# A change to a kernel

A Trainium2 kernel in Tile. Each change is traced through the code before it is run; then its result is given, and at the end why.

## The inputs

From the reference program:

~~~python
D_MODEL = 1024
BATCH = 1
SEQ = 1024
DEPTH = 2
GRID_W = 64
CTX_LEN = 256
N_EVEN = (DEPTH + 1) // 2
N_ODD = DEPTH // 2
EPS = 1e-6
ML_HEADS = 4
ML_DK = 64
ML_DV = 128
ML_CHUNK = 64
SC_WIDTH = D_MODEL // 2
CONV_K = 3
HYB_SIZES = (ML_HEADS * ML_DK, ML_HEADS * ML_DK, ML_HEADS * ML_DV, ML_HEADS * ML_DV, 4 * ML_HEADS, SC_WIDTH, SC_WIDTH, SC_WIDTH)
HYB_IN = sum(HYB_SIZES)
HYB_OUT = ML_HEADS * ML_DV + SC_WIDTH
ATT_HEADS = 16
KV_HEADS = 4
HEAD_DIM = 64
ATT_IN = (ATT_HEADS + 2 * KV_HEADS) * HEAD_DIM
Q_BLOCK = 128
ROPE_THETA = 10000.0
MLP_HIDDEN = 4 * D_MODEL
kernel_name = "hybrid_mlstm_conv_gqa_dit_trunk"
_drawn_inputs = setup_inputs
def setup_inputs(seed: int = 0) -> dict:
    key = jax.random.key(seed)
    ks = jax.random.split(key, 20)
    nrm = lambda k, shape, s: jax.random.normal(k, shape, jnp.float32) * s
    d = D_MODEL
    ig_b = nrm(ks[11], (N_EVEN, 2, ML_HEADS), 0.1)
    fg_b = jnp.linspace(3.0, 6.0, ML_HEADS, dtype=jnp.float32)[None, None, :] + nrm(ks[12], (N_EVEN, 2, ML_HEADS), 0.1)
    return {
        "x": nrm(ks[0], (BATCH, SEQ, d), 1.0),
        "c": nrm(ks[1], (BATCH, d), 1.0),
        "ctx": nrm(ks[2], (BATCH, CTX_LEN, d), 1.0),
        "c_ctx": nrm(ks[3], (d,), 1.0),
        "ada_w": nrm(ks[4], (DEPTH, d, 6 * d), d ** -0.5),
        "ada_b": nrm(ks[5], (DEPTH, 6 * d), 0.02),
        "norm1_g": 1.0 + nrm(ks[6], (DEPTH, d), 0.05),
        "norm2_g": 1.0 + nrm(ks[7], (DEPTH, d), 0.05),
        "mlp_w1": nrm(ks[8], (DEPTH, d, MLP_HIDDEN), d ** -0.5),
        "mlp_w2": nrm(ks[9], (DEPTH, MLP_HIDDEN, d), MLP_HIDDEN ** -0.5),
        "hyb_w_in": nrm(ks[10], (N_EVEN, d, HYB_IN), d ** -0.5),
        "hyb_gate_b": jnp.stack([ig_b, fg_b], axis=2).reshape(N_EVEN, 4 * ML_HEADS),
        "mlstm_norm_g": 1.0 + nrm(ks[13], (N_EVEN, ML_HEADS * ML_DV), 0.05),
        "conv_w": nrm(ks[14], (N_EVEN, CONV_K, SC_WIDTH), CONV_K ** -0.5),
        "hyb_w_out": nrm(ks[15], (N_EVEN, HYB_OUT, d), HYB_OUT ** -0.5),
        "att_w_in": nrm(ks[16], (N_ODD, d, ATT_IN), d ** -0.5),
        "q_norm_g": 1.0 + nrm(ks[17], (N_ODD, HEAD_DIM), 0.05),
        "k_norm_g": 1.0 + nrm(ks[18], (N_ODD, HEAD_DIM), 0.05),
        "att_w_out": nrm(ks[19], (N_ODD, ATT_HEADS * HEAD_DIM, d), (ATT_HEADS * HEAD_DIM) ** -0.5),
    }
def setup_inputs(seed=0):
    import zlib
    import numpy as np
    out = dict(_drawn_inputs(seed))
    spreads = {}
    factors = {'mlstm_norm_g': 6.503, 'q_norm_g': 8.0, 'k_norm_g': 8.0}
    for name, (base, spread) in spreads.items():
        noise = np.random.default_rng([zlib.crc32(name.encode()), seed]).standard_normal(out[name].shape)
        drawn = base * np.exp(spread * noise) if base else spread * noise
        out[name] = __import__('jax').numpy.asarray(drawn.astype(out[name].dtype))
    for name, factor in factors.items():
        out[name] = (out[name] * factor).astype(out[name].dtype)
    return out
~~~

## The kernel

This version passes the check below. Parts that the changes do not touch are left out, as marked.

~~~python
from contextlib import ExitStack
from functools import partial
import numpy as np
import concourse.bass as bass
import concourse.tile as tile
from concourse import mybir
from concourse.masks import make_identity
from concourse._compat import with_exitstack
F32 = mybir.dt.float32
F32R = mybir.dt.float32r
AF = mybir.ActivationFunctionType
ALU = mybir.AluOpType
AX = mybir.AxisListType
PSUM = bass.MemoryType.PSUM
DRAM = bass.MemoryType.DRAM
P = 128
D = 1024
SEQ = 1024
CTX = 256
KT = D // P
TBS = [(0, 512), (512, 512), (1024, 256)]
EPS = 1e-6
NEG = -1.0e30
HIDDEN = 4096
KEYS = SEQ + CTX
NTT = KEYS // P
def rope_tables():
    half = 32
# ... lines 29 to 38 left out
def trunk(ctx, tc, a, out):
    nc = tc.nc
    sp, act, dve, pool, pe = nc.sync, nc.scalar, nc.vector, nc.gpsimd, nc.tensor
    def opened(name, bufs=1, space=None, side=None):
        kw = {"space": space} if space is not None else {}
        if side is not None:
            kw["side"] = side
        return tc.tile_pool(name=name, bufs=bufs, reuse_waits="tile", **kw)
    const = ctx.enter_context(opened("const"))
    act_pool = ctx.enter_context(opened("act", 4))
    raw_pool = ctx.enter_context(opened("raw", 3))
    hl_pool = ctx.enter_context(opened("hl", 8))
    wctx = ExitStack()
    ctx.callback(wctx.close)
    hc_pool = wctx.enter_context(opened("hc", 2))
    dram = ctx.enter_context(opened("dram", 1, DRAM))
# ... lines 55 to 57 left out
    def psum():
        return ps_pool.tile([P, 512], F32, name="ps", tag="ps")
    ident = const.tile([P, P], F32, name="ident")
    make_identity(nc, ident)
    ones_f = const.tile([P, P], F32, name="ones_f")
# ... lines 63 to 71 left out
    def split(hi, lo, src, hi_eng=None, lo_eng=None):
        (hi_eng or act.copy)(out=hi, in_=src)
        (lo_eng or pool).tensor_tensor(out=lo, in0=src, in1=hi.bitcast(F32), op=ALU.subtract)
    def load_raw(src, shape):
        r = raw_pool.tile([P] + shape, F32, name="raw", tag="raw")
        sp.dma_start(out=r, in_=src)
        return r
    def load_split(src, shape, lo_eng=None, r=None):
        r = r or load_raw(src, shape)
        hi = hl_pool.tile([P] + shape, F32R, name="whi", tag="hl")
        lo = hl_pool.tile([P] + shape, F32R, name="wlo", tag="hl")
        split(hi, lo, r, lo_eng=lo_eng)
        return hi, lo
    def kt_view(w, c0, n):
        return w[:, c0:c0 + n].rearrange("(kt p) c -> p kt c", p=P)
# ... lines 87 to 91 left out
    sp.dma_start(out=rows1[0:8, :], in_=vec_rows(a["c"][0]))
    sp.dma_start(out=rows1[8:16, :], in_=vec_rows(a["c_ctx"]))
    sp.dma_start(out=rows1[16:64, :], in_=vec_rows(a["ada_b"][0]))
    sp.dma_start(out=rows1[64:72, :], in_=vec_rows(a["norm1_g"][0]))
    sp.dma_start(out=rows1[72:80, :], in_=vec_rows(a["norm1_g"][1]))
    sp.dma_start(out=rows1[80:88, :], in_=vec_rows(a["norm2_g"][0]))
    sp.dma_start(out=rows1[88:96, :], in_=vec_rows(a["norm2_g"][1]))
    sp.dma_start(out=rows1[96:108, :], in_=a["conv_w"][0].rearrange("k (r p) -> (k r) p", p=P))
    rows2 = pre_pool.tile([48, P], F32, name="rows2")
    sp.dma_start(out=rows2, in_=vec_rows(a["ada_b"][1]))
# ... lines 102 to 117 left out
    n1g = [cols[:, 48:56], cols[:, 56:64]]
    n2g = [cols[:, 64:72], cols[:, 72:80]]
    convw = cols[:, 80:92].rearrange("p (k i) -> p k i", k=3)
    pre.close()
    mod = [const.tile([P, 48, 2], F32, name=f"mod{l}") for l in range(2)]
    def ada_chunks(layer, chunks, tiles, rows_of):
        for ch in chunks:
# ... lines 125 to 139 left out
            dve.tensor_tensor(
                out=mod[layer][:, ch * 4:ch * 4 + 4, :],
                in0=tp[:, 0:8].rearrange("p (i w) -> p i w", w=2),
                in1=ada_bias[layer][:, ch * 4:ch * 4 + 4].unsqueeze(2).broadcast_to([P, 4, 2]),
                op=ALU.add,
            )
            yield
    bigs = [act_pool.tile([P, KT, 512], F32, name="ada", tag="act") for _ in range(4)]
    def quarters():
        big = bigs.pop(0)
        for q in range(4):
            yield big[:, q * 2:q * 2 + 2]
# ... lines 152 to 163 stand in the diff
                        accs.append(p.tile([P, 512], F32, name=f"aacc{w}", tag=f"aacc{w}"))
                    for k in range(2):
                        kt = q * 2 + k
                        c = cvec[:, kt, w:w + 1]
                        if kt == 0:
                            dve.tensor_scalar(out=accs[w], in0=r[:, k, :], scalar1=c, scalar2=None, op0=ALU.mult)
                        else:
                            dve.scalar_tensor_tensor(out=accs[w], in0=r[:, k, :], scalar=c, in1=accs[w], op0=ALU.mult, op1=ALU.add)
                yield
            for w in w_of(ch):
                tp = psum()
# ... lines 175 to 180 left out
    def step(it, n=1):
        for _ in range(n):
            if next(it, "end") == "end":
                return
    def norm_cols(layer, which, g):
        t = const.tile([P, 8, 2], F32, name=f"ng{layer}{which}")
        lo = 8 if which == 1 else 32
        n = 1 if (layer, which) == (1, 2) else 2
        dve.scalar_tensor_tensor(
            out=t[:, :, 0:n], in0=mod[layer][:, lo:lo + 8, 0:n], scalar=1.0,
            in1=g.unsqueeze(2).broadcast_to([P, 8, n]), op0=ALU.add, op1=ALU.mult)
        return t
    def new_xT(p, n=3):
        return [p.tile([P, KT, TBS[b][1]], F32, name=f"xT{b}") for b in range(n)]
    xs = ExitStack()
    x_pool = xs.enter_context(opened("x", 1, side="right"))
    xT = new_xT(x_pool)
    def load_x(tt, raw=False):
        src = a["x"][0][tt * P:(tt + 1) * P, :] if tt < 8 else a["ctx"][0][(tt - 8) * P:(tt - 7) * P, :]
        r = raw_pool.tile([P, D], F32, name="xr", tag="raw") if raw else hl_pool.tile([P, D], F32, name="xr", tag="hl")
        sp.dma_start(out=r, in_=src)
        b, off = tt // 4, (tt % 4) * P
        for half in range(2):
            tp = psum()
            for i in range(4):
                kt = half * 4 + i
                pe.transpose(tp[:, i * P:(i + 1) * P], r[:, kt * P:(kt + 1) * P], ident)
            eng = dve.tensor_copy if half else act.copy
            eng(out=xT[b][:, half * 4:half * 4 + 4, off:off + P], in_=tp.rearrange("p (i t) -> p i t", i=4))
    def new_h(b):
        n = TBS[b][1]
        if b < 2:
# ... lines 213 to 232 stand in the diff
        def stat(self):
            p, n = self.p, self.n
            ss = psum()
            pe.matmul(ss[:, 0:n], ones_r, self.hi, start=True, stop=False)
            pe.matmul(ss[:, 0:n], ones_r, self.lo, start=False, stop=True)
            self.rstd = self.keep([P, n], F32, name="rstd")
            act.activation(out=self.rstd, in_=ss[:, 0:n], func=AF.Ln, scale=1.0 / D, bias=eps_t)
            act.activation(out=self.rstd, in_=self.rstd, func=AF.Exp, scale=-0.5)
        def scaled(self, tiles):
            self.xn = [t[:, k, :] for t in tiles for k in range(4)]
            for kt, t in enumerate(self.xn):
                (dve if kt % 2 else pool).tensor_tensor(out=t, in0=self.xt[:, kt, :], in1=self.rstd, op=ALU.mult)
        def modulate(self, h):
            for kt in range(KT):
                hi, lo = h[0][:, kt, :], h[1][:, kt, :]
                ga, sh = self.g[:, kt, 0:1], self.shift[:, kt, 0:1]
                t = self.p.tile([P, self.n], F32, name="t", tag="t", bufs=2)
                if kt % 2:
                    dve.tensor_scalar(out=t, in0=self.xn[kt], scalar1=ga, scalar2=None, op0=ALU.mult)
                    act.activation(out=hi, in_=t, func=AF.Identity, bias=sh)
                    dve.scalar_tensor_tensor(out=lo, in0=t, scalar=sh, in1=hi.bitcast(F32), op0=ALU.add, op1=ALU.subtract)
                else:
                    act.activation(out=t, in_=self.xn[kt], func=AF.Identity, scale=ga, bias=sh)
                    split(hi, lo, t, lo_eng=dve)
        def apply(self):
# ... lines 258 to 264 stand in the diff
                    act.activation(out=hi[:, kt, :], in_=t, func=AF.Identity, bias=sh)
                    dve.scalar_tensor_tensor(out=lo[:, kt, :], in0=t, scalar=sh, in1=hi[:, kt, :].bitcast(F32), op0=ALU.add, op1=ALU.subtract)
                else:
                    pool.tensor_tensor(out=t, in0=self.xt[:, kt, :], in1=self.rstd, op=ALU.mult)
                    act.activation(out=t, in_=t, func=AF.Identity, scale=ga, bias=sh)
                    split(hi[:, kt, :], lo[:, kt, :], t, hi_eng=dve.tensor_copy if kt % 4 == 1 else None, lo_eng=dve)
            return hi, lo
    def mm3(ps, whi, wlo, hhi, hlo, start=True, stop=True, goes_on=False):
        pe.matmul(ps, whi, hhi, start=start, stop=False, skip_group_check=goes_on)
        pe.matmul(ps, whi, hlo, start=False, stop=False, skip_group_check=goes_on)
        pe.matmul(ps, wlo, hhi, start=False, stop=stop, skip_group_check=goes_on)
    def proj(ps, w, h, n):
        for kt in range(KT):
            mm3(ps[:, 0:n], w[0][:, kt, :], w[1][:, kt, :], h[0][:, kt, :], h[1][:, kt, :], kt == 0, kt == KT - 1)
    def add_gated(xT, b, m, ps, layer, gate):
        n, w = TBS[b][1], 0 if b < 2 else 1
        dve.scalar_tensor_tensor(
            out=xT[b][:, m, :], in0=ps[:, 0:n], scalar=mod[layer][:, gate * 8 + m, w:w + 1],
            in1=xT[b][:, m, :], op0=ALU.mult, op1=ALU.add)
# ... lines 284 to 286 left out
    nctx = ExitStack()
    np_ = nctx.enter_context(opened("nrm", 1, side="right"))
    s1 = mod[0][:, 0:8, :]
    norms = {}
    conv_w = lambda i: [load_split(kt_view(w_in, c0 + i * P, P), [KT, P], lo_eng=dve if i < 2 else None) for c0 in (2064, 2576, 1552)]
    def start(b, tts, keep=None):
        for tt in tts:
            load_x(tt, tt in (4, 5, 6))
        nb = Norm(np_, xT[b], b, None, s1, keep)
        norms[b] = nb
        for kt in range(KT):
            nb.square(kt, pool if b == 2 and kt % 2 == 0 else dve)
    def run_all(it):
        for _ in it:
# ... lines 301 to 307 left out
    norms[0].scaled([hc_pool.tile([P, 4, 512], F32, name="xn", tag="hc") for _ in range(2)])
    wc = conv_w(0)
    run_all(ada_chunks(0, (1, 3), quarters, np_rows))
    g1 = norms[0].g = norm_cols(0, 1, n1g[0])
# ... lines 312 to 358 left out
        norms[b].g = g1
        h[b] = norms[b].apply()
    def first(b, j):
        if (b, j) == (0, 0):
            normed(2)
            start(1, range(4, 8))
        if (b, j) == (2, 0):
            normed(1)
# ... lines 367 to 384 left out
    def park(b, layer):
        t = dram.tile([P, KT, TBS[b][1]], F32, name=f"park{layer}{b}")
        for q in range(4):
            sp.dma_start(out=t[:, 2 * q:2 * q + 2, :], in_=xT[b][:, 2 * q:2 * q + 2, :])
        return t
    def unpark(back, parked, b):
        for q in range(4):
            sp.dma_start(out=back[b][:, 2 * q:2 * q + 2, :], in_=parked[b][:, 2 * q:2 * q + 2, :])
    parked0 = [park(b, 0) for b in range(3)]
# ... lines 394 to 404 left out
    sp.dma_start(out=gbias, in_=a["hyb_gate_b"][0].unsqueeze(0).broadcast_to([P, 16]))
    mg = gt.tile([P, 512], F32, name="mg")
    sp.dma_start(out=mg, in_=a["mlstm_norm_g"][0].unsqueeze(0).broadcast_to([P, 512]))
    def tok_slice(tt):
        return tt // 4, (tt % 4) * P
    def load_cols(w, c0, n, lo_eng=None):
# ... lines 411 to 413 left out
        for kt in range(KT):
# ... lines 415 to 425 left out
    for half in (1, 0):
# ... lines 427 to 457 left out
        for f, src in ((0, ig_all), (1, fg_all)):
# ... lines 459 to 488 left out
        seq = gp([1, 2, 8, NTT], F32, name="seq")
# ... lines 490 to 534 left out
        sp.dma_start(out=u_d, in_=un)
        sp.dma_start(out=a_d, in_=av)
        yield
        gcp = psum()
        for k, src in enumerate((tg, wv, ev)):
# ... lines 540 to 543 left out
    for half in range(2):
# ... lines 545 to 578 left out
    mT.append(hc_pool.tile([P, 2, 4, 256], F32R, name="mT2", tag="hc"))
# ... lines 580 to 588 left out
        sp.dma_start(out=ub, in_=u_d[r0:r0 + 4, :].unsqueeze(0).broadcast_to([P, 4, P]))
# ... lines 590 to 601 left out
            kw = mw.tile([P, 4, 64], F32, name="kw", tag="kw", bufs=3)
# ... lines 603 to 609 left out
        first = tt not in kept
# ... lines 611 to 645 left out
    def outputs(d, step, ub, aq):
        tt = order[d][step]
        r0 = d * 64 + tt * 4
        first = step == 0
# ... lines 650 to 679 left out
        sp.dma_start(out=gso, in_=gso_d[tt].rearrange("p (h v) -> p h v", h=4))
        dve.tensor_tensor(out=ht, in0=ht, in1=hsum[tt], op=ALU.add)
        sq = mw.tile([P, P], F32, name="sqh", tag="sqh")
# ... lines 683 to 689 left out
    def turn(tt, ht):
# ... lines 691 to 695 left out
        hi, lo = mT[b][:, 0, :, off:off + P], mT[b][:, 1, :, off:off + P]
        split(hi, lo, tv, lo_eng=dve)
    def mlstm_out(b, m, py):
        n, ms = TBS[b][1], slice(m * P, (m + 1) * P)
        for i in range(4):
            mm3(py[:, 0:n], wm[i][0][:, ms], wm[i][1][:, ms], mT[b][:, 0, i, :], mT[b][:, 1, i, :], i == 0, i == 3)
# ... lines 702 to 704 left out
    sc, done, turned = {}, [], []
    nv = len(visits)
    BACK, FILL, NFILL, WHEN = 2, 19, 2, (1, 5)
    held = []
    for n in range(-3, nv + 3 + BACK):
# ... lines 710 to 720 left out
        if len(turned) > BACK or n > nv + 1 and turned:
            turn(*turned.pop(0))
        if done:
            r = done.pop(0)
            if r is not None:
                combine(*r)
                turned.append(r)
        if 0 <= n < nv:
            ub, _, aq, _ = sc.pop(n)
# ... lines 730 to 841 stand in the diff
            if p not in raws:
# ... lines 843 to 849 stand in the diff
                comb(s2, s1, a11, ALU.subtract)
                ss[p] = s1, s2
                v = s2
            elif i == 5:
                v = ss[p][0]
            elif i == 7:
                v = new()
                comb(v, a11, a21, ALU.subtract)
            elif i == 3:
                v = ss.pop(p)[1]
                comb(v, a12, v, ALU.subtract)
# ... lines 861 to 863 left out
        def products(p, i):
            if i in (1, 2, 5):
                bank = psum()
                if i == 1:
                    X[p] = bank
                elif i == 2:
                    Z[p] = bank
                else:
                    Z[p] = bank
# ... lines 873 to 885 stand in the diff
            act.activation(out=c, in_=c, func=AF.Square)
            return c
        def spill(p, i, t):
            sp.dma_start(out=hid_d[p // GROUP][i, :, p % GROUP, :], in_=t)
        def after(p, i):
# ... lines 891 to 897 stand in the diff
                us[p, 5] = copied(Z[p])
            elif i == 7:
                cs[p, 21] = squared(X[p], us.pop((p, 5)))
                spill(p, 2, cs[p, 21])
            elif i == 3:
                cs[p, 11] = squared(Z[p], us.pop((p, 6)))
                spill(p, 1, cs[p, 11])
            else:
# ... lines 906 to 912 stand in the diff
                comb(t2, b22, t1, ALU.subtract)
                spill(p, 6, t2)
                comb(b12, b22, b12, ALU.subtract)
                spill(p, 7, b12)
# ... lines 917 to 923 stand in the diff
        for n in range(LOOK):
            prep(*seq[n])
        late = []
        for n, (p, i) in enumerate(seq):
            if n + LOOK < len(seq):
                prep(*seq[n + LOOK])
            products(p, i)
            if n < len(early):
                late.append((p, i))
                if n + 1 == len(early):
                    begin()
                    for x in late:
                        after(*x)
            else:
# ... lines 938 to 944 stand in the diff
        new = lambda: sp_.tile([P, 512], F32, name="ssum", tag="ssum", bufs=10)
        def load(c):
            raws[c] = [act_pool.tile([P, GROUP, D], F32, name=f"w2{e}", tag="act") for e in "eo"]
            for q in range(GROUP):
                for e in range(2):
                    r0 = (2 * (c * GROUP + q) + e) * P
                    sp.dma_start(out=raws[c][e][:, q, :], in_=w2[r0:r0 + P, :])
        def prep(c, i, q):
# ... lines 953 to 977 left out
        X, Z = [None] * 4, [None] * 4
        GOES = {1: (0, 1), 2: (0, 1), 6: (0, 0), 5: (1, 0), 7: (1, 0), 3: (0, 0), 4: (1, 1)}
        def one(c, i, q, j):
            banks = X if i in (1, 6, 7, 4) else Z
            if q == 0 and FIRST[i]:
                banks[j] = psum()
            w, t, js = ws[c, i, q], ts[c, i, q], slice(j * P, (j + 1) * P)
            mm3(banks[j], w[:, 0, js], w[:, 1, js], t[:, 0], t[:, 1], FIRST[i] and q == 0, q == GROUP - 1, True)
# ... lines 986 to 991 stand in the diff
        for n, (c, i, q) in enumerate(items):
            if n + LOOK < len(items):
                prep(*items[n + LOOK])
            last = c == NPAIR // GROUP - 1
            if not (last and i == 4):
                for j in range(4):
                    one(c, i, q, j)
            elif q == GROUP - 1:
# ... lines 1000 to 1041 stand in the diff
        wv.extend(load_cols(a["att_w_in"][0], 1280, 256))
        for tt in (8, 9, 0, 1, 2, 3):
            pv = psum() if tt % 2 == 0 else pv
            half = pv[:, tt % 2 * 256:tt % 2 * 256 + 256]
            proj_tok(half, wv, h1, tt, 256)
            held.append((tt, half))
            if len(held) == LASTV:
                last()
        wk.extend(load_cols(a["att_w_in"][0], 1024, 256))
        for tt in (8, 9, 0, 1, 2, 3):
# ... lines 1052 to 1062 stand in the diff
    kst = [ap_.tile([P, 4, 2, TBS[b][1]], F32R, name=f"kst{b}") for b in range(3)]
    vst = ap_.tile([P, NTT * 4, 3, 64], F32R, name="vst")
    q_d = dram.tile([16, P, SEQ], F32, name="q_d")
    def score(k, qa_, nm, ps, pe, dve):
        i, qt, c = k // 12, k // 3 % 4, k % 3
        kv, n = i % 16 // 4, TBS[c][1]
        pe.matmul(ps[:, 0:n], qa_[:, qt * P:(qt + 1) * P], kst[c][:, kv, 0, :], start=True, stop=True)
        dve.tensor_reduce(out=nm[:, qt, c:c + 1], in_=ps[:, 0:n], axis=AX.X, op=ALU.max, negate=True)
    with opened("rope", 1, side="right") as rp:
        tab = hc_pool.tile([P, 2, 2, 8, 64], F32, name="tab", tag="hc")
        spill = hc_pool.tile([P, 4, 4, P], F32R, name="spill", tag="hc")
# ... lines 1074 to 1090 left out
        def heads(ps, tt, which):
            gq, rc, rs_ = gains[:, which], tab[:, which, 0], tab[:, which, 1]
            pv = ps[:, 0:256].rearrange("p (h d) -> p h d", h=4)
            if tt % 2:
                room = lambda i: rp.tile([P, 4, 64], F32, name="ef"[i], tag="ef"[i], bufs=2)
            else:
                room = lambda i: spill[:, 2 + i, tt // 2 % 2 * 2:tt // 2 % 2 * 2 + 2].rearrange("p a (b d) -> p (a b) d", b=2).bitcast(F32)
# ... lines 1098 to 1137 left out
        late = []
# ... lines 1139 to 1185 left out
        for keep in (2, 1, 0):
# ... lines 1187 to 1195 left out
        def __init__(self, engine):
            self.engine = engine
# ... lines 1198 to 1204 left out
    with opened("s", 3, PSUM) as scp, opened("st", 3, PSUM) as stp, opened("av", 2, PSUM) as avp, \
            opened("prob", 4, side="right") as bp, opened("sm", 4, side="right") as sm:
        blocks = [(b, hd) for b in range(2) for hd in range(16)]
        nb = len(blocks)
# ... lines 1209 to 1213 left out
            nms[i] = sm.tile([P, 4, 3], F32, name="nm", tag="nm")
# ... lines 1215 to 1234 left out
            pf = bp.tile([P, 512], F32, name="pf", tag="pf", bufs=PF)
            act_.activation(out=pf, in_=st, func=AF.Exp)
            pts[i, kt] = pf
        def part(i, kt):
            pf = pts[i, kt]
# ... lines 1240 to 1253 left out
        def finish(i):
            b, hd = blocks[i]
            if hd % 2 == 0:
                ofs[0] = ofs.get(0) or raw_pool.tile([P, 2, 512], F32, name="of", tag="raw")
            of, av = ofs[0], avs.pop(i)
            hs = slice((hd % 2) * 64, (hd % 2) * 64 + 64)
            act_.copy(out=of[hs, 0], in_=av[0:64])
            act_.activation(out=of[hs, 1], in_=av[64:128], func=AF.Ln)
            if hd % 2:
                act_.activation(out=of[:, 1], in_=of[:, 1], func=AF.Exp, scale=-1.0)
                outs.append((k + WAIT, i, of))
        def keep(i, of):
# ... lines 1266 to 1268 left out
        chunks = [(i, kt) for i in range(nb) for kt in range(NTT)]
# ... lines 1270 to 1272 left out
        PF, WAIT = 5, 3
        early = []
        qa[0], qa[1], nms[0] = ahead[:, 0], ahead[:, 1], nm0
        nms[1] = sm.tile([P, 4, 3], F32, name="nm", tag="nm")
# ... lines 1277 to 1306 left out
    at.close()
    ps_pool = ps_ctx.enter_context(opened("ps2", 8, PSUM))
    w_out = a["att_w_out"][0]
    lctx, rctx, x0ctx, x1ctx = ExitStack(), ExitStack(), ExitStack(), ExitStack()
    tbp = lctx.enter_context(opened("tb", 1))
    raw2 = lctx.enter_context(opened("raw2", 3))
    xT = [x1ctx.enter_context(opened("x1b", 1, side="right")).tile([P, KT, 512], F32, name="xT1")]
    np_ = rctx.enter_context(opened("nrm", 1, side="right"))
    xT.insert(0, x0ctx.enter_context(opened("x0b", 1, side="right")).tile([P, KT, 512], F32, name="xT0"))
    unpark(xT, parked1, 0)
    def att_out(b, m, py):
# ... lines 1318 to 1389 stand in the diff
    xT = new_xT(xctx.enter_context(opened("x3", 1)), 2)
    for b in (1, 0):
        unpark(xT, parked2, b)
    sp_ = sctx.enter_context(opened("fc2w", 1, side="right"))
    def put(b, kts=range(KT)):
        for tk in range(b * 4, b * 4 + 4):
            off = tok_slice(tk)[1]
            o = hl_pool.tile([P, 512], F32, name="part", tag="hl")
            tp = psum()
            for i in range(4):
                pe.transpose(tp[:, i * P:(i + 1) * P], xT[b][:, kts[i], off:off + P], ident)
# ... lines 1401 to 1409 stand in the diff
    fast_fc2(1, xT, sp_, hid_d, then)
    sctx.close()
    xctx.close()
    xs.close()
_INS = ['x', 'c', 'ctx', 'c_ctx', 'ada_w', 'ada_b', 'norm1_g', 'norm2_g', 'mlp_w1', 'mlp_w2', 'hyb_w_in', 'hyb_gate_b',
        'mlstm_norm_g', 'conv_w', 'hyb_w_out', 'att_w_in', 'q_norm_g', 'k_norm_g', 'att_w_out']
_OUTS = [((1, SEQ, D), "float32")]
def kernel(**inputs):
    import concourse.bacc as _bacc
# ... lines 1419 to 1421 left out
    arrays, args = {}, {}
    for name, v in [(n, inputs[n]) for n in _INS] + [("rope_c", cos), ("rope_s", sin)]:
        v = np.ascontiguousarray(v)
        arrays[f"in_{name}_dram"] = v
        args[name] = nc.dram_tensor(f"in_{name}_dram", v.shape, mybir.dt.from_np(v.dtype), kind="ExternalInput").ap()
# ... lines 1427 to 1432 left out
~~~

## The check

Each version is built for the chip and then run in the instruction-level simulator with its race detector on. The run must end, and the outputs must be finite and agree with the reference within bounds. A version can fail by a data race, a semaphore race, a deadlock, NaN or inf, wrong values, a read of memory that it has not written, or a refusal by the build. The simulator fills memory that was never written with NaN and refuses most reads of bytes that still belong to an earlier tile. Tile gives a tile its slot at its first write; tiles of one tag take their slots in the order in which the code first writes them, while other ready work may be reordered; a deadlock over slots is found when the kernel is built.

## Change 1, to the kernel above

~~~diff
--- before.py
+++ after.py
@@ -152,12 +152,12 @@
     def raws():
         while True:
             yield raw_pool.tile([P, 2, 512], F32, name="raw", tag="raw")
-    def ada_steps(p, layer, chunks, both):
+    def ada_steps(p, layer, chunks, both, raw_tile=None):
         w_of = lambda ch: (0, 1) if both(ch) else (0,)
         for ch in chunks:
             accs = []
             for q in range(4):
-                r = p.tile([P, 2, 512], F32, name="araw", tag="araw", bufs=2)
+                r = raw_tile() if raw_tile else p.tile([P, 2, 512], F32, name="araw", tag="araw", bufs=2)
                 sp.dma_start(out=r, in_=a["ada_w"][layer][q * 256:(q + 1) * 256, ch * 512:(ch + 1) * 512].rearrange("(kt p) c -> p kt c", p=P))
                 for w in w_of(ch):
                     if q == 0:
@@ -213,20 +213,21 @@
             return tuple(act_pool.tile([P, KT, n], F32R, name=f"h{b}{s}", tag="act") for s in "hl")
         return tuple(hc_pool.tile([P, KT, n], F32R, name=f"h{b}{s}", tag="hc") for s in "hl")
     class Norm:
-        def __init__(self, p, xt, b, g, shift, keep=None):
-            self.p, self.xt, self.b, self.g, self.shift = p, xt, b, g, shift
+        def __init__(self, p, xt, b, g, shift, keep=None, tbufs=2):
+            self.p, self.xt, self.b, self.g, self.shift, self.tbufs, self.done = p, xt, b, g, shift, tbufs, 0
             self.keep = keep or partial(p.tile, tag="rstd")
             self.n = TBS[b][1]
         def square(self, kt, add=dve):
             p, n = self.p, self.n
-            if kt == 0:
+            self.done += 1
+            if self.done == 1:
                 self.acc = p.tile([P, n], F32, name="acc", tag="acc")
                 act.activation(out=self.acc, in_=self.xt[:, kt, :], func=AF.Square)
             else:
                 sq = p.tile([P, n], F32, name="sq", tag="sq", bufs=2)
                 act.activation(out=sq, in_=self.xt[:, kt, :], func=AF.Square)
                 add.tensor_tensor(out=self.acc, in0=self.acc, in1=sq, op=ALU.add)
-            if kt == KT - 1:
+            if self.done == KT:
                 self.hi = p.tile([P, n], F32R, name="ahi", tag="ahi")
                 self.lo = p.tile([P, n], F32R, name="alo", tag="sq", bufs=2)
                 split(self.hi, self.lo, self.acc, hi_eng=dve.tensor_copy, lo_eng=dve)
@@ -258,7 +259,7 @@
             p, n, w = self.p, self.n, 0 if self.b < 2 else 1
             hi, lo = new_h(self.b)
             for kt in range(KT):
-                t = p.tile([P, n], F32, name="t", tag="t", bufs=2)
+                t = p.tile([P, n], F32, name="t", tag="t", bufs=self.tbufs)
                 ga, sh = self.g[:, kt, w:w + 1], self.shift[:, kt, w:w + 1]
                 if kt % 4 == 3:
                     dve.scalar_tensor_tensor(out=t, in0=self.xt[:, kt, :], scalar=ga, in1=self.rstd, op0=ALU.mult, op1=ALU.mult)
@@ -730,112 +731,23 @@
             done.append(outputs(*visits[n], ub, aq))
     assert not done and not turned
     ml.close()
-    x_pool = xs.enter_context(opened("x", 1, side="right"))
-    xT = new_xT(x_pool)
-    for b in range(3):
-        unpark(xT, parked0, b)
-    g2 = norm_cols(0, 2, n2g[0])
-    def project_out(p, bs, emit, xT, layer, g, h):
-        pend = None
-        for b in bs:
-            nb = Norm(p, xT[b], b, g, mod[layer][:, 24:32, :])
-            for m in range(KT):
-                py = held.pop(0) if held and b == 2 else psum()
-                if b < 2:
-                    emit(b, m, py)
-                add_gated(xT, b, m, py, layer, 2)
-                nb.square(m)
-                if m == WHEN[pend is not None and pend.b == 2] and pend is not None:
-                    pend.stat()
-                    h[pend.b] = pend.apply()
-            pend = nb
-        def finish():
-            pend.stat()
-            h[pend.b] = pend.apply()
-        return finish
-    def mlp(layer, h, xT, fp, head, last, first=lambda: None, extra=lambda: None, close=lambda: None, then=None, close_tail=lambda last: last(), done=lambda b: None):
-        w1, w2 = a["mlp_w1"][layer], a["mlp_w2"][layer]
-        nb, nm = len(h), HIDDEN // P
-        wa, wb, hid = {}, {}, {}
-        def fc1(m, b, quick=False):
-            n = TBS[b][1]
-            pf = psum()
-            proj(pf, wa[m], h[b], n)
-            s = fp.tile([P, n], F32, name="s", tag="s", bufs=2)
-            act.activation(out=s, in_=pf[:, 0:n], func=AF.Relu)
-            (dve if quick else pool).tensor_tensor(out=s, in0=s, in1=s, op=ALU.mult)
-            hid[m, b] = [fp.tile([P, n], F32R, name=f"s{x}", tag=f"s{x}", bufs=5) for x in "hl"]
-            split(*hid[m, b], s, lo_eng=dve)
-        def fc2(ms, b, then=lambda j: None):
-            n = TBS[b][1]
-            s_ = [hid.pop((m, b)) for m in ms]
-            for j in range(KT):
-                js = slice(j * P, (j + 1) * P)
-                py = psum()
-                for m, (shi, slo) in zip(ms, s_):
-                    mm3(py[:, 0:n], wb[m][0][:, js], wb[m][1][:, js], shi, slo, m == ms[0], m == ms[-1])
-                add_gated(xT, b, j, py, layer, 5)
-                then(j)
-        def get1(m, lo_eng=None):
-            wa[m] = load_split(kt_view(w1, m * P, P), [KT, P], lo_eng)
-        def get2(m, lo_eng=None):
-            wb[m] = load_split(w2[m * P:(m + 1) * P, :], [D], lo_eng)
-        get1(0)
-        get1(1)
-        get2(0, dve)
-        get2(1)
-        for b in head:
-            fc1(0, b, b == head[-1])
-            if b == head[0]:
-                first()
-            fc1(1, b, b == head[-1])
-            if b == head[-1]:
-                get1(2, dve)
-                fc1(2, head[0])
-            fc2((0, 1), b)
-        for m in range(2, nm - 1):
-            get2(m)
-            get1(m + 1)
-            for b in range(nb):
-                if (m, b) != (2, head[0]):
-                    fc1(m, b)
-                if m > 2:
-                    fc2((m - 1,), b)
-                if b < 2 or m % 8 == 3:
-                    extra()
-        get2(nm - 1)
-        close()
-        fc1(nm - 1, last[0], True)
-        for i, b in enumerate(last):
-            if i + 1 < nb:
-                fc1(nm - 1, last[i + 1], True)
-            after = then(b) if then else lambda j: None
-            def each(j):
-                after(j)
-                if j == 2 and i:
-                    done(last[i - 1])
-            fc2((nm - 2, nm - 1), b, each)
-        close_tail(partial(done, last[-1]))
     ORDER = (1, 2, 6, 5, 7, 3, 4)
     FIRST = {1: True, 2: True, 5: True, 6: False, 7: False, 3: False, 4: False}
     NPAIR = HIDDEN // P // 2
-    GROUP = 4
+    GROUP, CB, SB, UB = 4, 7, (3, 6), (3, 4)
     def comb(out, a_, b_, op, eng=None):
         (eng or dve).tensor_tensor(out=out, in0=a_, in1=b_, op=op)
     def hl_pair(src, n, lo_eng=None):
         w = hl_pool.tile([P, 2] + n, F32R, name="w", tag="hl")
         split(w[:, 0], w[:, 1], src, lo_eng=lo_eng or dve)
         return w
-    def fast_fc1(layer, tb, wp, raw_pools, hid_d, head, begin=lambda: None, extra=lambda: None):
+    def fast_fc1(layer, tb, wp, raw_tile, hid_d, head, begin=lambda: None, extra=lambda: None):
         w1 = a["mlp_w1"][layer]
         raws, ss, ws, X, Z, us, cs = {}, {}, {}, {}, {}, {}, {}
-        count = [0]
         def load(p):
             raws[p] = []
             for k in range(2):
-                rp = raw_pools[count[0] % len(raw_pools)]
-                count[0] += 1
-                r = rp.tile([P, 4, 256], F32, name="raw", tag="raw")
+                r = raw_tile([P, 4, 256])
                 sp.dma_start(out=r, in_=w1[k * 512:(k + 1) * 512, p * 256:(p + 1) * 256].rearrange("(kt p) c -> p kt c", p=P))
                 raws[p].append(r)
         def prep(p, i):
@@ -843,7 +755,7 @@
                 load(p)
             r0, r1 = raws[p]
             a11, a21, a12, a22 = r0[:, :, 0:P], r0[:, :, P:256], r1[:, :, 0:P], r1[:, :, P:256]
-            new = lambda: wp.tile([P, 4, P], F32, name="ssum", tag="ssum", bufs=4)
+            new = lambda: wp.tile([P, 4, P], F32, name="ssum", tag="ssum", bufs=SB[layer])
             if i == 6:
                 s1, s2 = new(), new()
                 comb(s1, a21, a22, ALU.add)
@@ -873,13 +785,13 @@
             bank = X[p] if i in (1, 6, 7, 4) else Z[p]
             w, t = ws.pop((p, i)), tb[i]
             for kt in range(4):
-                mm3(bank, w[:, 0, kt], w[:, 1, kt], t[:, 0, kt], t[:, 1, kt], FIRST[i] and kt == 0, kt == 3, True)
+                mm3(bank, w[:, 0, kt], w[:, 1, kt], t[0][:, kt], t[1][:, kt], FIRST[i] and kt == 0, kt == 3, True)
         def copied(bank):
-            u = wp.tile([P, 512], F32, name="u", tag="u", bufs=3)
+            u = wp.tile([P, 512], F32, name="u", tag="u", bufs=UB[layer])
             act.copy(out=u, in_=bank)
             return u
-        def squared(bank, add=None):
-            c = wp.tile([P, 512], F32, name="c", tag="c", bufs=9)
+        def squared(bank, add=None, early=False):
+            c = hl_pool.tile([P, 512], F32, name="c", tag="hl") if early else wp.tile([P, 512], F32, name="c", tag="c", bufs=CB)
             if add is not None:
                 comb(c, bank, add, ALU.add)
             act.activation(out=c, in_=bank if add is None else c, func=AF.Relu)
@@ -891,7 +803,7 @@
             if i == 1:
                 us[p, 1] = copied(X[p])
             elif i == 2:
-                cs[p, 12] = squared(Z[p], us.pop((p, 1)))
+                cs[p, 12] = squared(Z[p], us.pop((p, 1)), p < head)
             elif i == 6:
                 us[p, 6] = copied(X[p])
             elif i == 5:
@@ -906,7 +818,7 @@
                 b11, b12, b21 = (cs.pop((p, n)) for n in (11, 12, 21))
                 b22 = squared(X[p])
                 spill(p, 3, b22)
-                new = lambda: wp.tile([P, 512], F32, name="c", tag="c", bufs=9)
+                new = lambda: wp.tile([P, 512], F32, name="c", tag="c", bufs=CB)
                 t1, t2, t4 = new(), new(), new()
                 comb(t1, b12, b11, ALU.subtract)
                 spill(p, 5, t1)
@@ -917,7 +829,7 @@
                 comb(t4, b21, t2, ALU.subtract)
                 spill(p, 4, t4)
         early = [(p, i) for p in range(head) for i in (1, 2)]
-        seq = early + [(p, i) for p in range(head) for i in ORDER[2:]] + [(p, i) for p in range(head, NPAIR) for i in ORDER]
+        seq = early + [(p, 6) for p in range(head)] + [(p, i) for p in range(head) for i in ORDER[3:]] + [(p, i) for p in range(head, NPAIR) for i in ORDER]
         for p in range(head):
             load(p)
         LOOK = 3
@@ -938,7 +850,7 @@
                 after(p, i)
             if i == 4:
                 extra()
-    def fast_fc2(layer, xT, sp_, hid_d, then=lambda b, ks: None):
+    def fast_fc2(layer, xT, sp_, hid_d, then=lambda b, k: None):
         w2 = a["mlp_w2"][layer]
         raws, ss, ws, ts, fetched = {}, {}, {}, {}, {}
         items = [(c, i, q) for c in range(NPAIR // GROUP) for i in ORDER for q in range(GROUP)]
@@ -986,6 +898,8 @@
             if q == GROUP - 1:
                 half, b = GOES[i]
                 add_gated(xT, b, half * 4 + j, banks[j], layer, 5)
+                if c == NPAIR // GROUP - 1 and i in (2, 7, 3, 4):
+                    then(b, half * 4 + j)
         LOOK = 3
         for n in range(LOOK):
             prep(*items[n])
@@ -1000,42 +914,190 @@
                 for j in range(4):
                     for k in range(GROUP):
                         one(c, i, k, j)
-            if last and q == GROUP - 1:
-                if i == 2:
-                    then(1, range(0, 4))
-                elif i == 7:
-                    then(0, range(4, 8))
-                elif i == 3:
-                    then(0, range(0, 4))
-                elif i == 4:
-                    then(1, range(4, 8))
-    h = [None] * 3
-    fctx, nctx, actx = ExitStack(), ExitStack(), ExitStack()
-    fp = fctx.enter_context(opened("mlp", 1, side="right"))
+    class Blocks:
+        def __init__(self, p, g, shift):
+            self.p, self.g, self.shift, self.tb, self.n = p, g, shift, {}, 0
+        def temp(self, p=None):
+            self.n += 1
+            if p is not None and self.n % 3:
+                return p.tile([P, 512], F32, name="t", tag="t", bufs=8)
+            return self.p.tile([P, 512], F32, name="t", tag="t", bufs=4)
+        def scaled(self, nb, kt, p=None):
+            t = self.temp(p)
+            dve.scalar_tensor_tensor(out=t, in0=nb.xt[:, kt, :], scalar=self.g[:, kt, 0:1], in1=nb.rstd, op0=ALU.mult, op1=ALU.mult)
+            return t
+        def moved(self, t, kt):
+            act.activation(out=t, in_=t, func=AF.Identity, bias=self.shift[:, kt, 0:1])
+        def put(self, i, k, t):
+            split(self.tb[i][0][:, k], self.tb[i][1][:, k], t, lo_eng=dve)
+        def pair(self, i, new):
+            t = new([P, 2, 4, 512])
+            self.tb[i] = t[:, 0], t[:, 1]
+        def first(self, nb, new):
+            for i in (1, 2):
+                self.pair(i, new)
+                for k in range(4):
+                    kt = (i - 1) * 4 + k
+                    t = self.scaled(nb, kt)
+                    self.moved(t, kt)
+                    self.put(i, k, t)
+        def second(self, nb, new, new2, room=None):
+            f = lambda ap: ap.bitcast(F32)
+            hi, lo = (f(x) for x in self.tb[1])
+            for i in (6, 5):
+                self.pair(i, new)
+            for i in (7, 3):
+                self.pair(i, new2)
+            late = []
+            def rest(k, t22, t2, t3):
+                comb(t2, t22, t2, ALU.subtract)
+                self.put(5, k, t2)
+                self.put(7, k, t3)
+                self.put(3, k, t22)
+            for k in range(4):
+                t12, t22 = self.scaled(nb, k, room), self.scaled(nb, k + 4, room)
+                self.moved(t12, k)
+                self.moved(t22, k + 4)
+                t3, t2 = t12, self.temp(room)
+                comb(t3, t22, t12, ALU.subtract)
+                comb(t2, t3, hi[:, k], ALU.add)
+                comb(t2, t2, lo[:, k], ALU.add)
+                self.put(6, k, t2)
+                late.append((k, t22, t2, t3))
+                if room is None:
+                    rest(*late.pop())
+            for x in late:
+                rest(*x)
+        def last(self, hi4, lo4, temp):
+            self.tb[4] = hi4, lo4
+            f = lambda ap: ap.bitcast(F32)
+            for k in range(4):
+                t, u = temp(), temp()
+                for o, x in ((t, 0), (u, 1)):
+                    comb(o, f(self.tb[2][x][:, k]), f(self.tb[6][x][:, k]), ALU.subtract)
+                comb(t, t, u, ALU.add)
+                self.put(4, k, t)
+    act_big = lambda shape: act_pool.tile(shape, F32R, name="tb", tag="act")
+    class Later:
+        def tile(self, *args, **kw):
+            return self.p.tile(*args, **kw)
+    class Raws:
+        def __init__(self, pools):
+            self.pools, self.n = pools, 0
+        def __call__(self, shape):
+            self.n += 1
+            return self.pools[self.n % len(self.pools)].tile(shape, F32, name="raw", tag="raw")
+    def x_of(ctx_, b):
+        return ctx_.enter_context(opened(f"x{b}", 1, side="right")).tile([P, KT, TBS[b][1]], F32, name=f"xT{b}")
+    x2ctx, x1ctx, nctx, x0ctx, lctx, actx = (ExitStack() for _ in range(6))
+    g2 = norm_cols(0, 2, n2g[0])
+    shift = mod[0][:, 24:32, :]
+    x2 = x_of(x2ctx, 2)
+    x1 = x_of(x1ctx, 1)
     np_ = nctx.enter_context(opened("nrm", 1, side="right"))
-    fin = project_out(np_, (2, 0, 1), mlstm_out, xT, 0, g2, h)
-    g1 = g2 = ada1 = None
-    norms, h1, parked1 = [None] * 3, [None] * 3, {}
-    def first0():
-        nonlocal ada1
-        fin()
-        nctx.close()
-        ada1 = ada_steps(actx.enter_context(opened("adp", 1, side="right")), 1, range(12), lambda ch: ch < 4)
-    def close0():
-        nonlocal np_, g1, g2
-        step(ada1, 1000)
-        actx.close()
-        g1 = norm_cols(1, 1, n1g[1])
-        g2 = norm_cols(1, 2, n2g[1])
-        np_ = nctx.enter_context(opened("nrm", 1, side="right"))
-    def then0(b):
-        norms[b] = Norm(np_, xT[b], b, g1, mod[1][:, 0:8, :])
-        return norms[b].square
+    xT = [x_of(x0ctx, 0), x1, x2]
+    for b in (2, 0, 1):
+        unpark(xT, parked0, b)
+    nbs = [Norm(np_, xT[b], b, g2, shift, tbufs=4) for b in range(3)]
+    blocks = Blocks(np_, g2, shift)
+    parked2 = {}
+    for b in (2, 0, 1):
+        for m in range(KT):
+            py = held.pop(0) if b == 2 else psum()
+            if b < 2:
+                mlstm_out(b, m, py)
+            add_gated(xT, b, m, py, 0, 2)
+            nbs[b].square(m)
+            if (b, m) == (0, 5):
+                nbs[2].stat()
+                h2 = nbs[2].apply()
+            if (b, m) == (1, 1):
+                nbs[0].stat()
+                blocks.first(nbs[0], act_big)
+                parked2[0] = park(0, 2)
+    nbs[1].stat()
+    x0ctx.close()
+    tbp = lctx.enter_context(opened("tb", 1))
+    blocks.second(nbs[1], act_big, lambda shape: tbp.tile(shape, F32R, name="tb", tag="tb", bufs=2))
+    parked2[1] = park(1, 2)
+    nctx.close()
+    x1ctx.close()
+    raw2 = lctx.enter_context(opened("raw2", 2))
+    raw_tile = Raws((raw_pool, raw2, raw_pool, raw2, raw_pool))
+    ada1 = ada_steps(actx.enter_context(opened("adp", 1, side="right")), 1, range(12), lambda ch: ch < 4, lambda: raw_tile([P, 2, 512]))
+    def ctx_mlp(layer, h, fp, extra):
+        w1, w2 = a["mlp_w1"][layer], a["mlp_w2"][layer]
+        n, nm = CTX, HIDDEN // P
+        wa, wb, hid = {}, {}, {}
+        zero = fp.tile([P, P], F32R, name="zero")
+        act.activation(out=zero, in_=ones_f, func=AF.Copy, scale=0.0)
+        sums = [psum() for _ in range(4)]
+        def get(w, src, shape):
+            r = raw_tile([P] + shape)
+            sp.dma_start(out=r, in_=src)
+            return load_split(None, shape, pool, r)
+        def get1(m):
+            wa[m] = get(w1, kt_view(w1, m * P, P), [KT, P])
+        def get2(m):
+            wb[m] = get(w2, w2[m * P:(m + 1) * P, :], [D])
+        def fc1(m):
+            pf = psum()
+            proj(pf, wa.pop(m), h, n)
+            s = fp.tile([P, n], F32, name="s", tag="s", bufs=2)
+            act.activation(out=s, in_=pf[:, 0:n], func=AF.Relu)
+            act.activation(out=s, in_=s, func=AF.Square)
+            hid[m] = [fp.tile([P, n], F32R, name=f"s{x}", tag=f"s{x}", bufs=4) for x in "hl"]
+            split(*hid[m], s, lo_eng=dve)
+        def fc2(m):
+            shi, slo = hid.pop(m)
+            w = wb.pop(m)
+            for j in range(KT):
+                js = slice(j * P, (j + 1) * P)
+                mm3(sums[j // 2][:, j % 2 * n:(j % 2 + 1) * n], w[0][:, js], w[1][:, js], shi, slo, False, m == nm - 1, True)
+        get1(0)
+        get1(1)
+        for s in sums:
+            pe.matmul(s, zero, h[0][:, 0:2, :].rearrange("p k t -> p (k t)"), start=True, stop=True)
+        for m in range(nm):
+            fc1(m)
+            get2(m)
+            if m:
+                fc2(m - 1)
+            if m + 2 < nm:
+                get1(m + 2)
+            extra(m)
+        fc2(nm - 1)
+        for j in range(KT):
+            add_gated(xT, 2, j, sums[j // 2][:, j % 2 * n:(j % 2 + 1) * n], layer, 5)
+    with opened("ctx", 1, side="right") as fp:
+        ctx_mlp(0, h2, fp, lambda m: step(ada1) if m < 20 else None)
+    hid_d = [dram.tile([8, P, GROUP, 512], F32, name=f"hid0{c}") for c in range(NPAIR // GROUP)]
+    wp = actx.enter_context(opened("fc1w", 1, side="right"))
+    blocks.last(*(hc_pool.tile([P, 4, 512], F32R, name="tb4", tag="hc") for _ in range(2)),
+                lambda: wp.tile([P, 512], F32, name="c", tag="c", bufs=CB))
+    fast_fc1(0, blocks.tb, wp, raw_tile, hid_d, 0, extra=lambda: step(ada1, 3))
+    step(ada1, 1000)
+    actx.close()
+    lctx.close()
+    g1 = norm_cols(1, 1, n1g[1])
+    g2 = norm_cols(1, 2, n2g[1])
+    x3ctx, sctx = ExitStack(), ExitStack()
+    xT = new_xT(x3ctx.enter_context(opened("x3", 1)), 2) + [x2]
+    for b in (1, 0):
+        unpark(xT, parked2, b)
+    sp_ = sctx.enter_context(opened("fc2w", 1, side="right"))
+    np_ = nctx.enter_context(opened("nrm", 1, side="right"))
+    norms = [Norm(np_, xT[b], b, g1, mod[1][:, 0:8, :]) for b in range(3)]
+    h1, parked1 = [None] * 3, {}
     def done0(b):
         norms[b].stat()
         h1[b] = norms[b].apply()
         if b < 2:
             parked1[b] = park(b, 1)
+    def then0(b, k):
+        norms[b].square(k)
+        if norms[b].done == KT and b == 0:
+            done0(0)
     wv, wk, held, held_k = [], [], [], {}
     LASTV = 3
     def first_values(last):
@@ -1052,11 +1114,16 @@
             pk = psum() if tt % 2 == 0 else pk
             held_k[tt] = pk[:, tt % 2 * 256:tt % 2 * 256 + 256]
             proj_tok(held_k[tt], wk, h1, tt, 256)
-    mlp(0, h, xT, fp, (0, 2, 1), (2, 0, 1), first0, lambda: step(ada1), close0, then0, first_values, done0)
+    for k in range(KT):
+        norms[2].square(k)
+    done0(2)
+    fast_fc2(0, xT, sp_, hid_d, then0)
+    first_values(partial(done0, 1))
     h = h1
     nctx.close()
-    fctx.close()
-    xs.close()
+    sctx.close()
+    x2ctx.close()
+    x3ctx.close()
     w_in = a["att_w_in"][0]
     at = ExitStack()
     ap_ = at.enter_context(opened("att", 1, side="right"))
@@ -1318,72 +1385,34 @@
         if (b, m) == (0, 4):
             unpark(xT, parked1, 1)
         proj(py, load_split(kt_view(w_out, m * P, P), [KT, P], dve if early else None, early.pop(0) if early else None), o_t[b], 512)
-    tb = {}
     shift = mod[1][:, 24:32, :]
-    def normed_of(nb, kt, t):
-        pool.tensor_tensor(out=t, in0=nb.xt[:, kt, :], in1=nb.rstd, op=ALU.mult)
-        act.activation(out=t, in_=t, func=AF.Identity, scale=g2[:, kt, 0:1], bias=shift[:, kt, 0:1])
-    def temp():
-        return np_.tile([P, 512], F32, name="t", tag="t", bufs=4)
-    def tokens0(nb):
-        for i in (1, 2):
-            tb[i] = act_pool.tile([P, 2, 4, 512], F32R, name=f"tb{i}", tag="act")
-            for k in range(4):
-                t = temp()
-                normed_of(nb, (i - 1) * 4 + k, t)
-                split(tb[i][:, 0, k], tb[i][:, 1, k], t, lo_eng=dve)
-    def tokens1(nb):
-        for i in (6, 5):
-            tb[i] = act_pool.tile([P, 2, 4, 512], F32R, name=f"tb{i}", tag="act")
-        for i in (7, 3):
-            tb[i] = tbp.tile([P, 2, 4, 512], F32R, name=f"tb{i}")
-        f = lambda ap: ap.bitcast(F32)
-        for k in range(4):
-            t12, t22, t1 = temp(), temp(), temp()
-            normed_of(nb, k, t12)
-            normed_of(nb, k + 4, t22)
-            comb(t1, t12, f(tb[1][:, 0, k]), ALU.subtract)
-            comb(t1, t1, f(tb[1][:, 1, k]), ALU.subtract)
-            comb(t12, t22, t12, ALU.subtract)
-            t2 = temp()
-            comb(t2, t22, t1, ALU.subtract)
-            for i, t in ((6, t2), (5, t1), (7, t12), (3, t22)):
-                split(tb[i][:, 0, k], tb[i][:, 1, k], t, lo_eng=dve)
-    def tokens4(p4, wp):
-        tb[4] = p4.tile([P, 2, 4, 512], F32R, name="tb4")
-        f = lambda ap: ap.bitcast(F32)
-        for k in range(4):
-            t, u = (wp.tile([P, 512], F32, name="c", tag="c", bufs=9) for _ in range(2))
-            comb(t, f(tb[2][:, 0, k]), f(tb[6][:, 0, k]), ALU.subtract)
-            comb(u, f(tb[2][:, 1, k]), f(tb[6][:, 1, k]), ALU.subtract)
-            comb(t, t, u, ALU.add)
-            split(tb[4][:, 0, k], tb[4][:, 1, k], t, lo_eng=dve)
     nbs = [Norm(np_, xT[b], b, g2, shift) for b in range(2)]
+    blocks = Blocks(np_, g2, shift)
+    parked2 = {}
     for b in range(2):
         for m in range(KT):
             py = psum()
             att_out(b, m, py)
             add_gated(xT, b, m, py, 1, 2)
             nbs[b].square(m)
-            if (b, m) == (1, 3):
+            if (b, m) == (1, 1):
                 nbs[0].stat()
-                tokens0(nbs[0])
-                parked2 = {0: park(0, 2)}
+                blocks.first(nbs[0], act_big)
+                parked2[0] = park(0, 3)
     hid_d = [dram.tile([8, P, GROUP, 512], F32, name=f"hid1{c}") for c in range(NPAIR // GROUP)]
-    actx = ExitStack()
-    class Later:
-        def tile(self, *args, **kw):
-            return self.p.tile(*args, **kw)
-    wp = Later()
     nbs[1].stat()
-    tokens1(nbs[1])
-    parked2[1] = park(1, 2)
     x0ctx.close()
+    with opened("room", 1, side="right") as room:
+        blocks.second(nbs[1], act_big, lambda shape: tbp.tile(shape, F32R, name="tb", tag="tb", bufs=2), room)
+    parked2[1] = park(1, 3)
     rctx.close()
     x1ctx.close()
+    actx = ExitStack()
     p4 = actx.enter_context(opened("tb4p", 1, side="right"))
-    wp.p = actx.enter_context(opened("fc1w", 1, side="right"))
-    fast_fc1(1, tb, wp, [raw_pool, raw2], hid_d, 3, begin=lambda: tokens4(p4, wp))
+    wp = actx.enter_context(opened("fc1w", 1, side="right"))
+    t4 = p4.tile([P, 2, 4, 512], F32R, name="tb4")
+    fast_fc1(1, blocks.tb, wp, Raws((raw_pool, raw2)), hid_d, 3,
+             begin=lambda: blocks.last(t4[:, 0], t4[:, 1], lambda: wp.tile([P, 512], F32, name="c", tag="c", bufs=CB)))
     actx.close()
     lctx.close()
     xctx, sctx = ExitStack(), ExitStack()
@@ -1401,9 +1430,10 @@
             (dve.tensor_copy if tk % 2 else act.copy)(out=o, in_=tp)
             sp.dma_start(out=out[0, tk * P:(tk + 1) * P, kts[0] * P:kts[0] * P + 512], in_=o)
     waiting = []
-    def then(b, ks):
-        waiting.append((b, ks))
-        if (b, ks[0]) in ((0, 0), (1, 4)):
+    def then(b, k):
+        if k % 4 == 3:
+            waiting.append((b, range(k - 3, k + 1)))
+        if (b, k) in ((0, 3), (1, 7)):
             for x in waiting:
                 put(*x)
             waiting.clear()
~~~

### Trace

1. Hunks in order.
- `ada_steps` gains `raw_tile`. `Norm` gains `tbufs` and `done`, so `acc` is created at the first call of `square`, whatever its kt.
- The old `project_out` and `mlp` go. `fast_fc1` takes `raw_tile` and pairs in `tb`, with bufs from `CB`, `SB`, `UB`; an early `c` goes to tag `hl`.
- `fast_fc2` calls `then(b, half * 4 + j)` per block in its last group.
- `Blocks`, `Raws`, `ctx_mlp` are new. Layer 0 now runs the fast MLP for b 0 and 1, and `ctx_mlp` for b 2, with pools x2, x1, nrm, x0, tb, raw2, adp, ctx, fc1w, x3, fc2w and nrm again.
- `then0` is rewritten. Layer 1 uses `Blocks`, a `room` pool and park names 3; the final `then` takes single columns.

2. Is the algebra of `second` still right? `t3` = t22 - t12, `t2` = t3 + t11, so block 6 gets t22 - (t12 - t11), as before. `rest` then makes `t22 - t2` = t12 - t11 for 5, t3 for 7 and t22 for 3. All four match the removed `tokens1`.

3. Temporaries of `second`. In layer 0, `room` is None: three `t` per k against bufs=4, each finished by `rest` in the same trip. In layer 1, `first` leaves n = 8; the twelve calls give n = 9..20, of which 9, 12, 15, 18 go to nrm (4 slots) and eight to `room` (8 slots). The deferred `late` tiles fit exactly.

4. Norms of the projection loop, (2, 0, 1). `nbs[2]` reaches done 8 before `nbs[0]` starts, so its one `acc` is freed by its split first. `nbs[2].lo` keeps one of the two `sq` slots until stat at (0,5), and the removed code with `WHEN = (1, 5)` had that same holding time; the other slot carries the squares. `rstd` of 2 is freed by `apply` before stat of 0 at (1,1). Each norm's squares complete before the next begins.

5. PSUM seeding in `ctx_mlp`. `pe.matmul(s, zero, ..., start=True, stop=True)` writes zeros over all 512 columns of each of four banks, and sets their bits; later products use `start=False`. Two halves of one bank therefore add separately onto zero, which agrees with the Trainium skill's PSUM page: a matmul without `first_mm` adds where the bit is set. No second `start=True` clears those banks during the loop. `zero` is written by ACT from `ones_f` with scale 0.0, so it is finite.

6. Slots in `ctx_mlp`. Tag `hl` has eight slots: wa0, wa1, wb0, wa2 fill them as pairs. wb1 follows fc1(0), wa3 follows fc1(1), wb2 follows fc2(0), which the code places in trip 1. No held pair needs a later one.

7. Pool nesting. Right side: x2, x1, nrm, x0; closed x0, nrm, x1, leaving x2. Then adp, ctx (closed), fc1w, closed by `actx`; then fc2w, nrm, closed nrm, fc2w, x2. Left: tb, raw2 close before x3 opens. The nesting is last in, first out. fc2w's total cannot be formed, because lines of its tiles are left out.

8. Residuals. `park(0, 2)` comes after all eight adds of b=0; `unpark(xT, parked2, b)` restores them to x3. x2 stays in place and `ctx_mlp` adds to `xT[2]` before `norms[2].square`. Data flow holds.

9. Act tag at the end of `fast_fc2`. Group 3's two raw tiles may still be held when `done0(0)` takes two tiles for `h1[0]`; group 2's are done, so four slots suffice. `done0(1)` comes later, through `first_values`.

10. Now `then0` in the last group, c = 3. The order is 1, 2, 6, 5, 7, 3, 4, and `then` fires for i in (2, 7, 3, 4):
- i=2, GOES (0, 1): `norms[1].square(0..3)`, done 1..4.
- i=7, GOES (1, 0): `norms[0].square(4..7)`, done 1..4.
- i=3, GOES (0, 0): `norms[0].square(0..3)`, done 5..8, then `done0(0)`.
- i=4, GOES (1, 1): `norms[1].square(4..7)`, done 5..8.
So the two norms are interleaved.

11. Does each have its own accumulator? `self.acc = p.tile([P, n], F32, name="acc", tag="acc")` gives no bufs, and p is `np_ = nctx.enter_context(opened("nrm", 1, side="right"))`. There is one slot. `norms[2]` has let go of it, since `done0(2)` ran first. At i=2 `norms[1].acc` takes the slot and holds it until the split behind `if self.done == KT`, at i=4, j=3. At i=7 `norms[0].acc` asks for that same slot.

12. Could Tile get out by running the i=4 squares of `norms[1]` ahead of the blocked ACT write? Each such square needs a tile of tag `sq`, bufs=2. In code order `norms[0]` writes its `sq` tiles for kt 5, 6, 7, 0..3 and its `lo` before `norms[1]` writes the one for kt 4, and tiles of one tag keep that order. The tiles for kt 5 and 6 can be written, but each is released only by `add.tensor_tensor(out=self.acc, in0=self.acc, in1=sq, ...)`, which needs `norms[0].acc`. Cycle: `norms[0].acc` waits for release of `norms[1].acc`; that waits for the adds of kt 4..7; those wait for `sq` slots; those wait for adds into `norms[0].acc`.

13. Was the removed code safe from this? Its `fc2(..., each)` finished all eight columns of one b before the next b, so only one `acc` was open. Layer 1's final `then` squares nothing. The interleaving is new, and `done == 1` fixes only which kt comes first.

14. Remaining: the early `c` in `hl`, with head 3. Three tiles `cs[p, 12]` hold three of eight slots till i=4 of each pair, leaving five for rotating weights with LOOK 3. No cycle shows there. In layer 0 head is 0, so none are taken.

15. Weighing: the algebra, PSUM seed, parks and pool nesting hold on the printed lines. The slot cycle over `acc` and `sq` in the nrm pool exists on every schedule, since same-tag order is fixed, so it should be found when the kernel is built. A refusal for space in fc2w cannot be excluded but rests on unseen lines. The forecast is a deadlock.

Verdict before the run: it deadlocks (chance of passing: 4 in 100).

### Result

The version deadlocked.

~~~text
DeadlockException: Deadlock detected!
Tile tab_14102 (needed by I-14106, InstDMACopy from kernel.py::1145) is waiting for a slot of tag 'hc' of pool 'hc' (bufs=2); all of that tag's slots are held by h2h_11133, h2l_11134.
Tile acc_13473 (needed by I-13474, InstActivation from kernel.py::225) is waiting for a slot of tag 'acc' (without tag= or offset=, a tile's tag is its name) of pool 'nrm' (bufs=1); all of that tag's slots are held by acc_13203.
Tile sq_13493 (needed by I-13494, InstActivation from kernel.py::228) is waiting for a slot of tag 'sq' (without tag= or offset=, a tile's tag is its name) of pool 'nrm' (bufs=2); all of that tag's slots are held by sq_13479, sq_13486.
Tile whi_14442 (needed by I-14444, InstTensorCopy from kernel.py::73) is waiting for a slot of tag 'hl' of pool 'hl' (bufs=8); all of that tag's slots are held by whi_13720, whi_13726, whi_13930, whi_13936, wlo_13721, wlo_13727, wlo_13931, wlo_13937.
Tile raw_14864 (needed by I-14865, InstDMACopy from kernel.py::77) is waiting for a slot of tag 'raw' (without tag= or offset=, a tile's tag is its name) of pool 'raw' (bufs=3); all of that tag's slots are held by raw_14440, raw_14446, raw_14858.
If the tiles on a line above must be live at the same time, raise bufs= for their tag or give some of them another tag.
  line 1459, in kernel: with tile.TileContext(nc, schedule_with_timeline_sim=True) as tc:
~~~

## Trying a fix

Steps 10 to 12 found this: `acc_13473` is the accumulator of `norms[0]`, kept out by `acc_13203` of `norms[1]`, and `sq_13479` and `sq_13486` hold both `sq` slots so `sq_13493` cannot be written. The `hc`, `hl` and `raw` lines likely follow. A repair must open one accumulation at a time.

~~~diff
--- before.py
+++ after.py
@@ -1095,8 +1095,15 @@
         if b < 2:
             parked1[b] = park(b, 1)
+    delayed = []
     def then0(b, k):
+        if b == 1 and norms[0].done < KT:
+            delayed.append(k)
+            return
         norms[b].square(k)
         if norms[b].done == KT and b == 0:
             done0(0)
+            for kd in delayed:
+                norms[1].square(kd)
+            delayed.clear()
     wv, wk, held, held_k = [], [], [], {}
     LASTV = 3
~~~

The columns 0 to 3 of `norms[1]` are final after i=2 and stay in `xT[1]`, so squaring them after `done0(0)` reads the same values. By then the `acc`, `ahi` and `sq` tiles of `norms[0]` have all their uses in the code, so one `acc` slot suffices. No bytes are added to the unseen total of fc2w and nrm. A later fault in layer 1, or a space refusal that the deadlock hid, remains possible; passing is likelier. Chance of passing: 82 in 100.

The patched version passed the check.

The pass confirms that keeping `norms[1]` shut until `norms[0]` is finished clears the deadlock; the version was not run on a chip. The patch cures the fault for the check. It gives up the overlap of four squares of `norms[1]` with the last products for b=0. "A repair must open one accumulation at a time" is false: a second `acc` slot in `nrm`, where `square` creates the tile, is another place to mend, with more bytes.

## Why change 1 failed

The deciding rule is Tile's: a slot frees only after its tile's last use, and tiles of one tag are first written in code order. The second half is stated with the check.

On a chip. The build stops while the instructions are being ordered, so no program exists and nothing reaches a chip.

The trace in hindsight. The forecast was right, by the true cause. Steps 10 to 12 decided it, and they hold. Step 9's "group 2's are done" and step 7's fc2w total rest on left-out lines. The patched version's pass settles the doubts about space, the PSUM seed, the early `c` in `hl` and the act tag as far as the check goes, since the patch leaves those lines unchanged.

To carry over. When per-column callbacks move into a loop that visits output blocks in an interleaved order, list the accumulators open at once and compare them with bufs of their tag, then check whether the operations that would release one queue behind the other for a second tag.
